# A change to a kernel

A Trainium2 kernel in Tile. Each change is traced through the code before it is run; then its result is given, and at the end why.

## The inputs

From the reference program:

~~~python
D_MODEL = 2048
BATCH = 1
SEQ = 256
DEPTH = 1
RMS_EPS = 1e-6
RWKV_WIDTH = D_MODEL // 2
RWKV_HEAD = 64
RWKV_HEADS = RWKV_WIDTH // RWKV_HEAD
DECAY_RANK = 64
AAA_RANK = 64
GATE_RANK = 160
RWKV_GN_EPS = 64e-5
S5_WIDTH = D_MODEL // 2
S5_GROUP = 16
S5_GROUPS = S5_WIDTH // S5_GROUP
S5_STATE = 64
DT_MIN = 1e-3
DT_MAX = 1e-1
N_GROUPS = 4
EXPERTS_PER_GROUP = 8
N_EXPERTS = N_GROUPS * EXPERTS_PER_GROUP
TOP_K_INNER = 2
D_EXPERT = D_MODEL // 4
RWKV_SPLITS = [RWKV_WIDTH, 2 * RWKV_WIDTH, 3 * RWKV_WIDTH, 3 * RWKV_WIDTH + DECAY_RANK, 3 * RWKV_WIDTH + DECAY_RANK + AAA_RANK]
RWKV_COLS = 3 * RWKV_WIDTH + DECAY_RANK + AAA_RANK + GATE_RANK
IN_SPLITS = [RWKV_COLS, RWKV_COLS + S5_WIDTH, RWKV_COLS + S5_WIDTH + D_MODEL]
IN_COLS = RWKV_COLS + S5_WIDTH + 2 * D_MODEL
kernel_name = "hybrid_rwkv7_s5_hmoe_block"
~~~

The reference program's inputs, by name, type and shape:

~~~text
x: float32 [1, 256, 2048]
norm_mix_g: float32 [1, 2048]
w_in: float32 [1, 2048, 8480]
rwkv_mu: float32 [1, 3360]
rwkv_w0: float32 [1, 1024]
rwkv_w_up: float32 [1, 64, 1024]
rwkv_a0: float32 [1, 1024]
rwkv_a_up: float32 [1, 64, 1024]
rwkv_g_up: float32 [1, 160, 1024]
rwkv_k_k: float32 [1, 1024]
rwkv_k_a: float32 [1, 1024]
rwkv_r_k: float32 [1, 16, 64]
rwkv_ln_w: float32 [1, 1024]
rwkv_ln_b: float32 [1, 1024]
rwkv_w_out: float32 [1, 1024, 2048]
s5_lam_re: float32 [1, 64, 64]
s5_lam_im: float32 [1, 64, 64]
s5_log_step: float32 [1, 64]
s5_b_re: float32 [1, 64, 64, 16]
s5_b_im: float32 [1, 64, 64, 16]
s5_c_re: float32 [1, 64, 16, 64]
s5_c_im: float32 [1, 64, 16, 64]
s5_d: float32 [1, 1024]
s5_w_glu_v: float32 [1, 1024, 2048]
s5_w_glu_g: float32 [1, 1024, 2048]
w_out: float32 [1, 2048, 2048]
norm_ffn_g: float32 [1, 2048]
router_group_w: float32 [1, 2048, 4]
router_group_b: float32 [1, 4]
router_expert_w: float32 [1, 2048, 32]
router_expert_b: float32 [1, 32]
moe_w_gate: float32 [1, 32, 2048, 512]
moe_w_up: float32 [1, 32, 2048, 512]
moe_w_down: float32 [1, 32, 512, 2048]
norm_final_g: float32 [2048]
~~~

## The kernel

This version passes the check below. Parts that the changes do not touch are left out, as marked.

~~~python
import math
from contextlib import ExitStack
import concourse.bass as bass
import concourse.tile as tile
from concourse import mybir
from concourse.masks import make_identity
from concourse._compat import with_exitstack
F32 = mybir.dt.float32
F32R = mybir.dt.float32r
I32 = mybir.dt.int32
AF = mybir.ActivationFunctionType
OP = mybir.AluOpType
AX = mybir.AxisListType
PSUM = bass.MemoryType.PSUM
DRAM = bass.MemoryType.DRAM
T = 256
D = 2048
W = 1024
NE = 32
CAP = 64
# ... lines 21 to 33 left out
class Paced:
    def __init__(self, eng, kind, clk):
        self._e, self._k, self._c = eng, kind, clk
# ... lines 37 to 61 left out
_BLOCKS = (["u%d" % j for j in range(8)] + ["lora", "xg"] + [c + str(j) for c in "rkv" for j in range(8)] +
           ["ga%d" % j for j in range(16)] + ["gb%d" % j for j in range(16)])
@with_exitstack
def hybrid_block(ctx: ExitStack, tc: tile.TileContext, x, win, win32, par, lora, gup, sb, sc, wglu, wro, wout,
# ... lines 66 to 68 left out
    cp = ctx.enter_context(tc.tile_pool(name="cp", bufs=1))
    ar = ctx.enter_context(tc.tile_pool(name="ar", bufs=1))
    psA = ctx.enter_context(ExitStack())
    pm = psA.enter_context(tc.tile_pool(name="pm", bufs=1, space=PSUM))
    sf = psA.enter_context(tc.tile_pool(name="sf", bufs=1))
    sw = psA.enter_context(tc.tile_pool(name="sw", bufs=1))
# ... lines 75 to 171 stand in the diff
        act.copy(hi, src)
        dve.tensor_tensor(lo, src, hi.bitcast(F32), op=OP.subtract)
    hv = Halves()
    def mm3(ps, w, a, start, stop):
        for i, (x_, y_) in enumerate(((0, 0), (0, 1), (1, 0))):
            pe.matmul(ps, lhsT=w[x_], rhs=a[y_], start=start and i == 0, stop=stop and i == 2)
# ... lines 178 to 191 stand in the diff
    mask = cp.tile([128, 2, 128], F32, name="mask")
    dve.tensor_scalar(mask[:, 0], jp, 0.0, None, op0=OP.is_gt)
    dve.tensor_scalar(mask[:, 1], jp, 0.0, None, op0=OP.is_ge)
    bones = cp.tile([128, 128], F32, name="bones")
# ... lines 196 to 212 left out
    dve.tensor_scalar(om_mu, P("mu", 0, 27), -1.0, 1.0, op0=OP.mult, op1=OP.add)
# ... lines 214 to 222 left out
    def hk(k):
        return [t[k // 8][:, (k % 8) * 256:(k % 8 + 1) * 256] for t in hT]
    ps = psd()
# ... lines 226 to 233 left out
    xs, rr = [], []
    for i in range(2):
        sq = slot("sq")
        ss = stile([128, 1], "ss", 4)
        act.activation(sq, xt[i], AF.Square, accum_out=ss)
        xs.append(sq)
        rr.append(ss)
    for i in range(2):
        r = rstd(rr[i], c_rms, 1.0 / D)
        for g in range(4):
            cs = slice(g * 512, (g + 1) * 512)
            dve.tensor_scalar(xs[i][:, cs], xt[i][:, cs], r, None, op0=OP.mult)
    hr = slot("hr")
    for g in range(4):
        for i in range(2):
            ps = psd()
            for j in range(4):
                pe.transpose(ps[:, j * 128:(j + 1) * 128], xs[i][:, (4 * g + j) * 128:(4 * g + j + 1) * 128], ident)
            w_ = hr[:, (g % 2 * 2 + i) * 512:(g % 2 * 2 + i + 1) * 512].rearrange("p (j t) -> p j t", j=4)
            dve.tensor_mul(w_, ps.rearrange("p (j t) -> p j t", j=4),
                           P("mixg", 4 * g, 4)[:, :, None].to_broadcast([128, 4, 128]))
            o = 4 * g % 8 * T
# ... lines 256 to 274 stand in the diff
        nc.gpsimd.dma_start(Bt, sb)
        Cc = slot("Cc")
        nc.gpsimd.dma_start(Cc, sc)
        c = {n: stile([128, 32], "c5" + n, 1) for n in
             ("step", "re", "th", "rho", "fh", "fl", "f", "t0", "t1", "t2", "cs", "sn", "kr", "ki")}
        act.activation(c["step"], P("lst", 0, 32), AF.Exp)
        yield 0
        lre, lim = P("lre", 0, 32), P("lim", 0, 32)
# ... lines 283 to 298 left out
        dve.tensor_mul(c["cs"], c["cs"], c["rho"])
        dve.tensor_scalar(c["cs"], c["cs"], 1.0, None, op0=OP.subtract)
# ... lines 301 to 332 left out
        dve.tensor_mul(CINv, Cv[:, 0], kib)
        yield 0
# ... lines 335 to 340 stand in the diff
        def tables(q):
            if q % 2 == 0:
                pairs[q // 2] = slot("s5e")
            o = (q % 2) * 3 * T
            E = pairs[q // 2][:, o:o + 3 * T].rearrange("p (a t) -> p a t", a=3)
            act.activation(E[:, 0], iot, AF.Copy, scale=c["fh"][:, q:q + 1])
# ... lines 347 to 390 left out
        while ("u", 0) not in done:
            yield "wait"
        bus = {0: bu_of(0)}
        prods, yps = {}, {}
        for q in range(32):
# ... lines 396 to 398 left out
            if q + 1 < 32:
                while ("u", (q + 1) // 4) not in done:
# ... lines 401 to 408 stand in the diff
            yield 0
            step_tables()
            if q % 4 == 0:
# ... lines 412 to 417 stand in the diff
            dve.tensor_tensor_scan(V2[:, :T], rho, V1[:, :T], 0.0, op0=OP.mult, op1=OP.add)
            dve.tensor_tensor_scan(V2[:, T:], rho, V1[:, T:], 0.0, op0=OP.mult, op1=OP.add)
# ... lines 420 to 433 stand in the diff
            act.activation(St["u"][:, hs], St["u"][:, hs], AF.Gelu_apprx_tanh)
            yield 0
# ... lines 436 to 441 stand in the diff
        pool.dma_start(lor, lora)
        RK, VB = St["rk", hf], St["vb", hf]
        r_, k_ = RK[:, :1024], RK[:, 1024:]
        v_, bo = VB[:, :1024], VB[:, 1024:]
        col = lambda n, b: P(n, 4 * hf + b)
# ... lines 447 to 463 left out
        for b in B4:
            for i, (dst, bias) in enumerate(((s_, "w0"), (a_, "a0"))):
# ... lines 466 to 468 left out
                act.activation(blk(dst, b), ps[:, :T], AF.Sigmoid, bias=col(bias, b))
            ps = psd()
# ... lines 471 to 476 stand in the diff
        for m in range(8):
            dve.tensor_tensor_scan(IP[:, m], ones, s_[:, m * 128:(m + 1) * 128], 0.0, op0=OP.mult, op1=OP.add)
        fac = stile([128, 4], "fac")
        mid = stile([128, 8, 1], "mid")
# ... lines 481 to 485 left out
        act.activation(PP, IP, AF.Exp, scale=-C0)
        act.activation(IP, IP, AF.Exp, scale=C0)
        sfac = stile([128, 4], "sfac")
        act.activation(sfac, fac, AF.Exp, scale=-C0)
        act.activation(mid, mid, AF.Exp, scale=C0)
# ... lines 491 to 507 left out
        dve.tensor_mul(m8(BK[:, 1024:]), m8(k1), IP)
        yield 0
# ... lines 510 to 515 stand in the diff
            ps = psd()
            for b in B4:
                pe.transpose(ps[:, b * 128:(b + 1) * 128], src[:, b * T + c * 128:b * T + c * 128 + 128], ident)
            act.copy(TM[:, i * 512:(i + 1) * 512], ps)
# ... lines 520 to 522 left out
        for b in B4:
            rkb = stile([128, 128], "rkb")
            dve.tensor_scalar(rkb, bones, col("rk", b), None, op0=OP.mult)
            ps = psd()
# ... lines 527 to 532 stand in the diff
        def score(o, b, c, hp, ki, a):
            pr = slice(64 * hp, 64 * hp + 64)
            lh = BK[pr, ki * 1024 + (2 * b + c) * 128:ki * 1024 + (2 * b + c + 1) * 128]
            rh = ar4[pr, 2 * b + c, a]
# ... lines 537 to 549 left out
        def upto(dst, c):
# ... lines 551 to 563 left out
        for bb in range(4):
            pr = slice(32 * bb, 32 * bb + 32)
# ... lines 566 to 577 left out
        for s in range(31):
            n, w = s + 1, 31 - s
            tv = tm[:, :n * w].rearrange("p (a b) -> p a b", a=n)
            dve.tensor_mul(tv, A3[:, s:s + 1, s + 1:].to_broadcast([64, n, w]),
                           T3[:, 0:n, s:s + 1].to_broadcast([64, n, w]))
# ... lines 583 to 596 stand in the diff
            m_of = lambda h: (c * 2 + h % 2) * 4 + h // 2
            mat = lambda X, h: X[:, m_of(h) * 128:(m_of(h) + 1) * 128]
# ... lines 599 to 604 stand in the diff
                pe.matmul(Gp[:, 64 * h:64 * h + 64], lhsT=mat(KA, h), rhs=VT[c][:, 64 * h:64 * h + 64],
                          start=(h == 0), stop=False, skip_group_check=True)
            if c:
# ... lines 608 to 615 stand in the diff
                pr = slice(32 * bb, 32 * bb + 32)
                act.copy(Gs[pr], Gp[pr])
                yield
                for h in range(8):
                    pe.matmul(Up[pr, 64 * h:64 * h + 64], lhsT=TL[pr, m_of(h)], rhs=Gs[pr, 64 * h:64 * h + 64],
                              start=(h == 0), stop=True, skip_group_check=True)
# ... lines 622 to 628 left out
            if c == 0:
# ... lines 630 to 635 left out
                for hp in range(2):
                    pr = slice(64 * hp, 64 * hp + 64)
# ... lines 638 to 640 left out
            for b in B4:
                yo = yp[:, 128 * b:128 * b + 128]
                for hp in range(2):
# ... lines 644 to 646 left out
                    pe.matmul(o, lhsT=U[:, hs], rhs=rv(h, 0), start=True, stop=False, skip_group_check=True)
                    pe.matmul(o, lhsT=VT[c][:, hs], rhs=rv(h, 1), start=False, stop=not c,
                              skip_group_check=True)
                if c:
                    pe.matmul(yo, lhsT=Sb[:, b], rhs=ar4[:, 2 * b + c, 1], start=False, stop=True,
# ... lines 652 to 658 stand in the diff
        q1 = slot("gn")[:, :1024]
        gut = slot("gu")
# ... lines 661 to 683 left out
        for b in B4:
            ps = psd()
            pe.matmul(ps[:, :T], lhsT=gu1[:, bcol(b)], rhs=St["xg1"], start=True, stop=False)
            pe.matmul(ps[:, :T], lhsT=gu2[:, bcol(b)], rhs=St["xg2"], start=False, stop=True)
            dve.tensor_add(blk(YY, b), blk(YY, b), blk(bo, b))
# ... lines 689 to 694 stand in the diff
        yield from rwkv(0)
        yield from rwkv(1)
    def shift(dst, ps, mcol, M=128):
        mu = P("mu", mcol)[:M]
        act.activation(dst, ps[:M, :T], AF.Copy, scale=om_mu[:M, mcol:mcol + 1])
        dve.scalar_tensor_tensor(dst[:, 1:], ps[:M, :T - 1], mu, dst[:, 1:], op0=OP.mult, op1=OP.add)
    sg = [[None, None], [None, None]]
    sgj = lambda i, j: sg[i][j // 8][:, (j % 8) * T:(j % 8 + 1) * T]
    def front():
# ... lines 704 to 710 left out
        ps = yield from proj()
# ... lines 712 to 717 left out
        ps = yield from proj()
# ... lines 719 to 721 left out
        ps = yield from proj(32)
        shift(xg2, ps, 26, 32)
        act.activation(xg2, xg2, AF.Sigmoid)
# ... lines 725 to 730 stand in the diff
                    ps = yield from proj()
                    shift(t[:, o + b * T:o + (b + 1) * T], ps, 8 * ti + 4 * hf + b)
                    yield
            St["rk", hf], St["vb", hf] = RK, VB
            dbg("rk%d" % hf, RK, [128, 2048])
            done.add(("v", hf))
# ... lines 737 to 742 stand in the diff
                if j % 8 == 7:
                    g = sg[i][j // 8]
                    act.activation(g, g, AF.Sigmoid)
                yield
# ... lines 747 to 772 stand in the diff
        Y = (slot("Yh", F32R), slot("Yl", F32R))
# ... lines 774 to 795 stand in the diff
            d = next(sd)
        except StopIteration:
            alive = False
# ... lines 799 to 821 stand in the diff
    dve.tensor_mul(rwt, rwt, P("ffng", 0, 16)[:, :, None].to_broadcast([128, 16, 36]))
    ssp = cp.tile([128, 2, 4], F32, name="ssp")
    pl = psd()
    for n in range(4):
# ... lines 826 to 831 stand in the diff
                    a = [t[:, i * 128:(i + 1) * 128] for t in mix(k)]
                    wk = [t[:, kk * 512:(kk + 1) * 512] for t in w]
                    for x_, y_ in ((0, 0), (0, 1), (1, 0)):
                        pe.matmul(pss[i], lhsT=a[x_], rhs=wk[y_], start=(k == 0 and x_ + y_ == 0),
                                  stop=(k == 15 and x_ == 1))
        for i in range(2):
# ... lines 838 to 856 stand in the diff
    psB = ctx.enter_context(ExitStack())
    pq = psB.enter_context(tc.tile_pool(name="pq", bufs=1, space=PSUM))
    pools[0] = psB.enter_context(tc.tile_pool(name="sB", bufs=1))
    def pst(tag, bufs, shape=(128, 512)):
        cnt[0] += 1
# ... lines 862 to 874 stand in the diff
    def first_max(src, w, nm):
        m = R(nm + "m", [1])
        dve.tensor_reduce(m, src, axis=AX.X, op=OP.max)
        eq = R(nm + "e", [w])
        dve.tensor_tensor(eq, src, m.to_broadcast([128, 2, w]), op=OP.is_lt)
        dve.scalar_tensor_tensor(eq, eq, 100.0, iot[:, None, 0:w].to_broadcast([128, 2, w]), op0=OP.mult, op1=OP.add)
        ix = R(nm + "i", [1])
        dve.tensor_reduce(ix, eq, axis=AX.X, op=OP.min)
        oh = R(nm + "o", [w])
# ... lines 884 to 890 left out
    gs = R("gs", [1])
    dve.tensor_reduce(gs, ge, axis=AX.X, op=OP.add)
# ... lines 893 to 895 left out
    for g in range(4):
        for i in range(2):
            src = lg[:, i, 4 + 8 * g:12 + 8 * g]
# ... lines 899 to 913 left out
    w2 = R("w2", [1])
    dve.tensor_mul(w2, w1, e2)
    asg = R("asg", [32])
    gts = R("gts", [32])
# ... lines 918 to 934 left out
    pos = R("pos", [32])
    dve.scalar_tensor_tensor(pos, pp[:, 0:64].rearrange("p (i e) -> p i e", i=2), 1.0, asg, op0=OP.add, op1=OP.mult)
    dve.tensor_scalar(pos, pos, 1.0, None, op0=OP.subtract)
    dbg("pos", pos, [128, 64])
    ovf = R("ovf", [32])
    dve.scalar_tensor_tensor(ovf, pos, float(CAP), gts, op0=OP.is_ge, op1=OP.mult)
    ov1 = R("ov1", [32])
    dve.tensor_scalar(ov1, pos, float(CAP), None, op0=OP.is_ge)
    ov2 = cp.tile([128, 1], F32, name="ov2")
    dve.tensor_reduce(ov2, ov1, axis=AX.XY, op=OP.max)
    pov = pst("tr", 2)
    pe.matmul(pov[:, 0:1], lhsT=onesm, rhs=ov2, start=True, stop=True)
    ovn = cp.tile([128, 1], F32, name="ovn")
# ... lines 948 to 997 stand in the diff
    for _ in gather(0):
        pass
    gq = iter(())
    sq_ = iter(())
    for e in range(NE):
        if e % 4 == 0 and e // 4 + 1 < NE // 4:
# ... lines 1004 to 1014 stand in the diff
                    for hh in range(2):
                        pe.matmul(gu[64 * hh:64 * hh + 64, ti * 256:(ti + 1) * 256], lhsT=lh(k),
                                  rhs=wt[:, kk * 512 + hh * 256:kk * 512 + (hh + 1) * 256],
                                  start=(k == 0 and ti == 0), stop=(k == 15), skip_group_check=True)
# ... lines 1019 to 1026 stand in the diff
        hps = pst("tr", 2)
        for j in range(2):
            pe.transpose(hps[:, j * 128:(j + 1) * 128], hd[:, j * 128:(j + 1) * 128], ident)
        hT_ = stile([128, 256], "hT_")
# ... lines 1031 to 1090 stand in the diff
        sq = slot("sq")
        ss = stile([128, 1], "ss", 4)
        act.activation(sq, acc[i], AF.Square, accum_out=ss)
        r = rstd(ss, c_rms, 1.0 / D)
        for n in range(2):
            cs = slice(n * 1024, (n + 1) * 1024)
            dve.scalar_tensor_tensor(sq[:, cs], acc[i][:, cs], r, fg[:, cs], op0=OP.mult, op1=OP.mult)
            nc.sync.dma_start(out[i * 128:(i + 1) * 128, cs], sq[:, cs])
def _lay_out(inputs):
    import numpy as np
    f = {k: np.asarray(v) for k, v in inputs.items()}
    win = f["w_in"][0].reshape(16, 128, 8480)
    r0, k0, v0, lo, xg, u0, ga, gb = 0, 1024, 2048, 3072, 3200, 3360, 4384, 6432
# ... lines 1104 to 1109 left out
    w32 = win[:, :, 3328:3360].transpose(1, 0, 2).reshape(128, 512)
    col = lambda a: a.reshape(-1, 128).T
    mu = f["rwkv_mu"][0]
# ... lines 1113 to 1122 left out
    lora = np.concatenate([f["rwkv_w_up"][0], f["rwkv_a_up"][0]], axis=0)
# ... lines 1124 to 1132 left out
    wglu = gl_.reshape(2, 8, 128, 16, 128).transpose(3, 2, 0, 1, 4).reshape(16, 128, 2048)
    wro = f["rwkv_w_out"][0].reshape(8, 128, 8, 2, 128).transpose(2, 1, 3, 0, 4).reshape(8, 128, 2048)
    rwm = np.concatenate([f["router_group_w"][0], f["router_expert_w"][0]], axis=1)
    rbm = np.concatenate([f["router_group_b"][0], f["router_expert_b"][0]])[None]
    return dict(x=f["x"][0], win=W1.reshape(66, 128, 2048), win32=w32, par=par, lora=lora, gup=f["rwkv_g_up"][0],
                sb=sb.reshape(128, 2048), sc=scm.reshape(128, 2048), wglu=wglu, wro=wro, wout=f["w_out"][0],
                rw=rwm.reshape(16, 128, 36).transpose(1, 0, 2), rb=rbm, mg=f["moe_w_gate"][0], mu_=f["moe_w_up"][0],
                md=f["moe_w_down"][0], fing=f["norm_final_g"][None])
_OUTS = [((T, D), "float32")]
def kernel(**inputs):
# ... lines 1143 to 1153 left out
    shape, dtype = _OUTS[0]
# ... lines 1155 to 1159 left out
~~~

## The check

Each version is built for the chip and then run in the instruction-level simulator with its race detector on. The run must end, and the outputs must be finite and agree with the reference within bounds. A version can fail by a data race, a semaphore race, a deadlock, NaN or inf, wrong values, a read of memory that it has not written, or a refusal by the build. The simulator fills memory that was never written with NaN and refuses most reads of bytes that still belong to an earlier tile. Tile gives a tile its slot at its first write; tiles of one tag take their slots in the order in which the code first writes them, while other ready work may be reordered; a deadlock over slots is found when the kernel is built.

## Change 1, to the kernel above

~~~diff
--- before.py
+++ after.py
@@ -75,97 +75,103 @@
     pools = [sf]
     dr = ctx.enter_context(tc.tile_pool(name="dr", bufs=1, space=DRAM))
     cnt = [0]
-    NA = 19
-    NW = 3
+    NA, NB, NW = 18, 4, 3
+    live = [0]
     def dbg(name, ap, shape):
         if DBG is not None:
             DBG(nc, name, ap, shape)
     def slot(name, dtype=F32):
         cnt[0] += 1
+        live[0] += 1
+        assert live[0] <= NA, name
         dbg("alloc", f"{name}_{cnt[0]}", None)
         return ar.tile([128, 2048], dtype, tag="a", bufs=NA, name=f"{name}_{cnt[0]}")
+    def half(name, dtype=F32):
+        cnt[0] += 1
+        return ar.tile([128, 1024], dtype, tag="b", bufs=NB, name=f"{name}_{cnt[0]}")
+    def free(n=1):
+        live[0] -= n
+    def room(n):
+        return live[0] + n <= NA
     def stile(shape, tag, bufs=2, dtype=F32):
         cnt[0] += 1
         return pools[0].tile(shape, dtype, tag=tag, bufs=bufs, name=f"{tag}_{cnt[0]}")
     clk = {"pe": 0.0, "dve": 0.0, "act": 0.0}
     act, dve, pe = Paced(nc.scalar, "act", clk), Paced(nc.vector, "dve", clk), Paced(nc.tensor, "pe", clk)
     pool = nc.gpsimd
-    class Stream:
-        def __init__(self):
-            self.src, self.key, self.tiles = [], {}, {}
-            self.issued = 0
-            self.depth = 2
-        def add(self, key, dst, src):
-            self.key[key] = len(self.src)
-            self.src.append((dst, src))
-        def issue(self, upto):
-            while self.issued < min(upto, len(self.src)):
-                t = slot("wt")
-                view, src = self.src[self.issued]
-                nc.sync.dma_start(view(t), src)
-                self.tiles[self.issued] = t
-                self.issued += 1
-        def get(self, key):
-            i = self.key[key]
-            self.issue(i + self.depth)
-            return self.tiles.pop(i)
-    ws = Stream()
-    flat = lambda t: t
-    v3 = lambda a: (lambda t: t.rearrange("p (a b) -> p a b", a=a))
     halves = []
     rkv = lambda hf: ["%s%d" % (c, 4 * hf + j) for c in "rkv" for j in range(4)]
     blocks = lambda c, n: ["%s%d" % (c, j) for j in range(n)]
-    for n in (blocks("u", 8) + ["lora", "xg", "w32"] + rkv(0) + blocks("gb", 16) + rkv(1) + blocks("ga", 16) +
-              blocks("glu", 16) + blocks("ro", 8)):
+    SEGS = (blocks("u", 8) + ["lora", "xg", "w32"], rkv(0), blocks("gb", 16), rkv(1), blocks("ga", 16),
+            blocks("glu", 16), blocks("ro", 8))
+    for n in sum(SEGS, []):
         if n == "w32":
-            ws.add(n, lambda t: t[:, :512], win32)
-            halves.append((n, 0, 512))
+            halves.append((win32, 512))
             continue
-        ws.add(n, flat, wglu[int(n[3:])] if n[:3] == "glu" else wro[int(n[2:])] if n[:2] == "ro" else win[_BLOCKS.index(n)])
-        halves += [(n, 0, 1024), (n, 1024, 1024)]
+        w = wglu[int(n[3:])] if n[:3] == "glu" else wro[int(n[2:])] if n[:2] == "ro" else win[_BLOCKS.index(n)]
+        halves += [(w[:, 0:1024], 1024), (w[:, 1024:2048], 1024)]
     for n in range(4):
-        for kg in range(4):
-            ws.add("wo%d_%d" % (n, kg), v3(4),
-                   wout[kg * 512:(kg + 1) * 512, n * 512:(n + 1) * 512].rearrange("(k p) c -> p k c", p=128))
-            halves += [("wo%d_%d" % (n, kg), 0, 1024), ("wo%d_%d" % (n, kg), 1024, 1024)]
+        for kh in range(8):
+            halves.append((wout[kh * 256:(kh + 1) * 256, n * 512:(n + 1) * 512].rearrange("(k p) c -> p k c", p=128), 1024))
+    etiles = []
     for e in range(NE):
         for kg in range(4):
-            for nm, src in (("g", mg), ("u", mu_)):
-                ws.add("m%s%d_%d" % (nm, e, kg), v3(4),
-                       src[e, kg * 512:(kg + 1) * 512, :].rearrange("(k p) c -> p k c", p=128))
+            for src in (mg, mu_):
+                etiles.append((4, src[e, kg * 512:(kg + 1) * 512, :].rearrange("(k p) c -> p k c", p=128)))
         for kg in range(4):
-            ws.add("md%d_%d" % (e, kg), flat, md[e, kg * 128:(kg + 1) * 128, :])
+            etiles.append((1, md[e, kg * 128:(kg + 1) * 128, :]))
+    class Experts:
+        def __init__(self):
+            self.n = self.pos = self.spare = 0
+            self.t = {}
+        def issue(self, upto=10 ** 6, spare=0):
+            while self.n < min(upto, len(etiles)) and room(1 + spare):
+                t = slot("wt")
+                k, src = etiles[self.n]
+                nc.sync.dma_start(t.rearrange("p (k c) -> p k c", k=k) if k > 1 else t, src)
+                self.t[self.n] = t
+                self.n += 1
+        def next(self):
+            self.issue(self.pos + 1)
+            self.pos += 1
+            return self.t.pop(self.pos - 1)
+        def done(self, n):
+            free(n)
+            self.issue(spare=self.spare)
+    xw = Experts()
     class Halves:
         def __init__(self):
-            self.pos = self.nh = self.nl = 0
-            self.hi, self.lo, self.src, self.raw = {}, {}, {}, None
-        def make_hi(self, upto):
-            while self.nh < min(upto, len(halves)):
-                key, o, w = halves[self.nh]
-                if o == 0:
-                    self.raw = ws.get(key)
-                i = self.nh
-                self.src[i] = self.raw[:, o:o + w]
-                t = sw.tile([128, 1024], F32R, tag="wh", bufs=NW + 1, name=f"wh{i}")
-                if w < 1024:
-                    pool.memset(t[:, w:w + 128].bitcast(F32), 0.0)
-                act.copy(t[:, :w], self.src[i])
-                self.hi[i] = t
-                self.nh += 1
-        def make_lo(self, upto):
-            while self.nl < min(upto, self.nh):
-                i = self.nl
-                w = halves[i][2]
-                t = sw.tile([128, 1024], F32R, tag="wl", bufs=NW, name=f"wl{i}")
-                if w < 1024:
-                    pool.memset(t[:, w:w + 128].bitcast(F32), 0.0)
-                dve.tensor_tensor(t[:, :w], self.src.pop(i), self.hi[i].bitcast(F32)[:, :w], op=OP.subtract)
-                self.lo[i] = t
-                self.nl += 1
+            self.pos = self.nd = self.nh = self.nl = 0
+            self.raw, self.hi, self.lo = {}, {}, {}
+        def load(self, upto):
+            while self.nd < min(upto, len(halves)):
+                src, w = halves[self.nd]
+                t = half("wr")
+                d = t[:, :w] if len(src.shape) == 2 else t.rearrange("p (k c) -> p k c", k=2)
+                nc.sync.dma_start(d, src)
+                self.raw[self.nd] = t
+                self.nd += 1
+        def make(self, n, tag, bufs):
+            w = halves[n][1]
+            t = sw.tile([128, 1024], F32R, tag=tag, bufs=bufs, name=f"{tag}{n}")
+            if w < 1024:
+                pool.memset(t[:, w:w + 128].bitcast(F32), 0.0)
+            return t, w
         def next(self):
             i = self.pos
-            self.make_hi(i + NW + 1)
-            self.make_lo(i + NW)
+            while self.nh < min(i + NW + 1, len(halves)):
+                n = self.nh
+                self.load(n + NB - 1)
+                t, w = self.make(n, "wh", NW + 1)
+                act.copy(t[:, :w], self.raw[n][:, :w])
+                self.hi[n] = t
+                self.nh += 1
+            while self.nl < min(i + NW, len(halves)):
+                n = self.nl
+                t, w = self.make(n, "wl", NW)
+                dve.tensor_tensor(t[:, :w], self.raw.pop(n)[:, :w], self.hi[n].bitcast(F32)[:, :w], op=OP.subtract)
+                self.lo[n] = t
+                self.nl += 1
             self.pos += 1
             return self.hi.pop(i), self.lo.pop(i)
     def split(hi, lo, src):
@@ -178,14 +184,14 @@
     xt = [slot("x") for _ in range(2)]
     for i in range(2):
         nc.sync.dma_start(xt[i], x[i * 128:(i + 1) * 128, :])
-    ws.issue(4)
+    hv.load(NB - 1)
     prm = cp.tile([128, NPC], F32, name="prm")
     nc.gpsimd.dma_start(prm, par)
     def P(n, j=0, w=1):
         return prm[:, PC[n] + j:PC[n] + j + w]
     ident = cp.tile([128, 128], F32, name="ident")
     make_identity(nc, ident)
-    jp = cp.tile([128, 128], F32, name="jp")
+    jp = half("jp")[:, :128]
     pool.iota(jp, pattern=[[1, 128]], base=0, channel_multiplier=-1, allow_small_or_imprecise_dtypes=True)
     iot = cp.tile([128, T], F32, name="iot")
     pool.iota(iot, pattern=[[1, T]], base=0, channel_multiplier=0, allow_small_or_imprecise_dtypes=True)
@@ -256,19 +262,28 @@
             hi, lo = (t[g // 2][:, o:o + 4 * T].rearrange("p (j t) -> p j t", j=4)[:, :, i * 128:(i + 1) * 128]
                       for t in hT)
             split(hi, lo, w_)
-    del xt
+    del xt, xs, hr
+    free(5)
     done = set()
     def proj(ncol=128):
         ps = pmm()
-        for i in range(2 if ncol == 128 else 1):
+        if ncol == 32:
             w = hv.next()
-            nk = 1024 // 128 if ncol == 128 else 16
-            for kk in range(nk):
-                k = i * 8 + kk
-                mm3(ps[:, :T], [t[:, kk * ncol:kk * ncol + 128] for t in w], hk(k), k == 0, k == 15)
-            if i == 0 and ncol == 128:
+            for k in range(16):
+                mm3(ps[:, :T], [t[:, k * 32:k * 32 + 128] for t in w], hk(k), k == 0, k == 15)
+                if k == 7:
+                    yield
+            return ps
+        yield from block([hk(k) for k in range(16)], ps)
+        return ps
+    def block(acts, ps):
+        n = len(acts)
+        for k in range(n):
+            if k % 8 == 0:
+                w = hv.next()
+            mm3(ps[:, :T], [t[:, k % 8 * 128:k % 8 * 128 + 128] for t in w], acts[k], k == 0, k == n - 1)
+            if k % 4 == 3 and k < n - 1:
                 yield
-        return ps
     St = {}
     def s5():
         Bt = slot("Bt")
@@ -335,6 +350,7 @@
         dve.tensor_mul(tv, Cv[:, 1], krb)
         yield 0
         dve.scalar_tensor_tensor(CINv, CINv, -1.0, tv, op0=OP.mult, op1=OP.subtract)
+        free(2)
         yield 0
         Btv = Bt.rearrange("p (b a m) -> p b a m", b=8, a=2)
         pairs = {}
@@ -401,8 +417,9 @@
                     yield "wait"
                 bus[q + 1] = bu_of(q + 1)
             E, bu = Es.pop(q), bus.pop(q)
-            wv = slot("s5v")
-            V1, V2, pA, pB = (wv[:, i * 2 * T:(i + 1) * 2 * T] for i in range(4))
+            if q % 2 == 0:
+                wv = slot("s5v")
+            V1, V2 = (wv[:, (q % 2 * 2 + i) * 2 * T:(q % 2 * 2 + i + 1) * 2 * T] for i in range(2))
             b3 = bu.rearrange("p (a t) -> p a t", a=2)
             dve.tensor_mul(V1.rearrange("p (a t) -> p a t", a=2), b3, E[:, 0:1].to_broadcast([128, 2, T]))
             dve.tensor_mul(V2.rearrange("p (a t) -> p a t", a=2), b3, E[:, 1:3])
@@ -412,6 +429,8 @@
                 yps[q // 4] = psd()
             if q:
                 out_of(q - 1, *prods.pop(q - 1), yps[(q - 1) // 4])
+                if q % 2 == 0:
+                    free()
             dve.tensor_sub(V1[:, :T], V1[:, :T], V2[:, T:])
             dve.tensor_sub(V1[:, T:], V1[:, T:], V2[:, :T])
             rho = c["rho"][:, q:q + 1].to_broadcast([128, T])
@@ -420,14 +439,17 @@
             yield 0
             step_tables()
             z3 = V2.rearrange("p (a t) -> p a t", a=2)
-            dve.tensor_mul(pA.rearrange("p (a t) -> p a t", a=2), z3, E[:, 0:1].to_broadcast([128, 2, T]))
-            dve.tensor_mul(pB.rearrange("p (a t) -> p a t", a=2), z3, E[:, 1:3])
-            prods[q] = (pA, pB)
+            dve.tensor_mul(V1.rearrange("p (a t) -> p a t", a=2), z3, E[:, 0:1].to_broadcast([128, 2, T]))
+            dve.tensor_mul(z3, z3, E[:, 1:3])
+            prods[q] = (V1, V2)
+            if q % 2:
+                free()
             if q and q % 4 == 0:
                 skip_of(q // 4 - 1, yps.pop(q // 4 - 1))
             yield 0
         yield
         out_of(31, *prods.pop(31), yps[7])
+        free(3)
         skip_of(7, yps.pop(7))
         for i in range(2):
             hs = slice(i * 1024, (i + 1) * 1024)
@@ -436,6 +458,8 @@
         done.add("z")
     def rwkv(hf):
         while ("v", hf) not in done:
+            yield "wait"
+        while not room(7):
             yield "wait"
         B4 = range(4)
         lor = slot("lor")[:, :1024]
@@ -471,6 +495,7 @@
             pe.matmul(ps[:, :T], lhsT=hsel_t[:, b], rhs=nrm, start=True, stop=True)
             dve.scalar_tensor_tensor(blk(k1, b), blk(k_, b), col("kk", b), ps[:, :T], op0=OP.mult, op1=OP.mult)
             yield 0
+        free()
         PI = slot("PI")
         PP, IP = (PI[:, i * 1024:(i + 1) * 1024].rearrange("p (m t) -> p m t", m=8) for i in range(2))
         ones = cst[:, 4:5].to_broadcast([128, 128])
@@ -510,6 +535,7 @@
         dve.tensor_mul(ar4[:, :, 1], m8(r_), PP)
         yield 0
         dve.tensor_mul(s_, r_, k1)
+        free(3)
         yield 0
         TM = slot("TM")
         for i, (src, c) in enumerate(((v_, 0), (v_, 1), (BK[:, :1024], 0), (BK[:, 1024:], 0))):
@@ -527,6 +553,9 @@
             pe.matmul(ps[:, :T], lhsT=rkb, rhs=blk(s_, b), start=True, stop=True)
             dve.tensor_mul(blk(bo, b), blk(v_, b), ps[:, :T])
             yield 0
+        free()
+        while not room(4):
+            yield "wait"
         psc = [psd(), psd()]
         for p_ in psc:
             dve.memset(p_, 0.0)
@@ -583,14 +612,16 @@
             dve.tensor_add(T3[:, 0:n, s + 1:], T3[:, 0:n, s + 1:], tv)
             yield 0
         pool.dma_start(td, TT)
-        TL = stile([128, 16, 32], "TL", 1)
+        free()
+        ug = slot("ug")
+        U, Gs, Sb = ug[:, 0:512], ug[:, 512:1024], ug[:, 1024:1536].rearrange("p (b t) -> p b t", b=4)
+        TL = ug[:, 1536:].rearrange("p (m t) -> p m t", m=16)
         for bb in range(4):
             pool.dma_start(TL[32 * bb:32 * bb + 32],
                            td.rearrange("(m b) (j t) -> j m b t", b=4, j=32)[:, :, bb, :])
         R = slot("R")
         yield from upto(R, 0)
         YY = v_
-        Sb = stile([128, 4, 128], "Sb", 1)
         pool.memset(Sb, 0.0)
         yield 3.0
         for c in range(2):
@@ -599,6 +630,7 @@
             if c:
                 R = slot("R")
                 yield from upto(R, 1)
+                free()
             rv = lambda h, ki: R[:, ((h % 2) * 8 + (h // 2) * 2 + ki) * 128:((h % 2) * 8 + (h // 2) * 2 + ki + 1) * 128]
             Gp = psd()
             for h in range(8):
@@ -608,8 +640,6 @@
                 for b in B4:
                     pe.matmul(Gp[:, 128 * b:128 * b + 128], lhsT=ar4[:, 2 * b + c, 0], rhs=Sb[:, b],
                               start=False, stop=False, skip_group_check=True)
-            U = stile([128, 512], "U", 1)
-            Gs = stile([128, 512], "Gs", 1)
             pool.memset(U, 0.0)
             Up = psd()
             for bb in range(4):
@@ -652,7 +682,9 @@
                               skip_group_check=True)
             act.copy(YY.rearrange("p (b c t) -> p b c t", b=4, c=2)[:, :, c],
                      yp.rearrange("p (b t) -> p b t", b=4))
+            free()
             yield
+        free(5)
         dbg("y%d" % hf, YY, [128, 1024])
         if hf == 0:
             St["yf"] = slot("Yf")
@@ -689,6 +721,7 @@
             o = (4 * hf + b) * T
             dve.tensor_mul(St["yf"][:, o:o + T], blk(YY, b), ps[:, :T])
             yield 0
+        free(3)
         done.add(("y", hf))
     def side():
         yield from s5()
@@ -725,6 +758,8 @@
         St["xg1"], St["xg2"] = xg1, xg2
         yield
         def rkv(hf):
+            while not room(2):
+                yield "drain"
             RK, VB = slot("RK"), slot("VB")
             for ti, (t, o) in enumerate(((RK, 0), (RK, 1024), (VB, 0))):
                 for b in range(4):
@@ -737,6 +772,8 @@
         def gate(i):
             for j in range(16):
                 if j % 8 == 0:
+                    while not room(1):
+                        yield "drain"
                     sg[i][j // 8] = slot("sg")
                 ps = yield from proj()
                 act.copy(sgj(i, j), ps[:, :T])
@@ -747,26 +784,30 @@
         def glu():
             while "z" not in done:
                 yield "drain"
+            while not room(2):
+                yield "drain"
             z = (slot("zh", F32R), slot("zl", F32R))
             for i in range(2):
                 hs = slice(i * 1024, (i + 1) * 1024)
                 split(z[0][:, hs], z[1][:, hs], St["u"][:, hs])
+            free()
+            zk = [[t[:, k * T:(k + 1) * T] for t in z] for k in range(8)]
             for j in range(16):
                 pv, pg = pmm(), pmm()
-                for ps in (pv, pg):
-                    w = hv.next()
-                    for k in range(8):
-                        mm3(ps[:, :T], [t[:, k * 128:(k + 1) * 128] for t in w],
-                            [t[:, k * T:(k + 1) * T] for t in z], k == 0, k == 7)
-                    yield
+                yield from block(zk, pv)
+                yield
+                yield from block(zk, pg)
                 tg = stile([128, T], "tg")
                 act.activation(tg, pg[:, :T], AF.Sigmoid)
                 dve.tensor_mul(sgj(1, j), sgj(1, j), tg)
                 dve.tensor_mul(sgj(1, j), sgj(1, j), pv[:, :T])
+                yield
+            free(2)
         yield from rkv(0)
         yield from gate(1)
         yield from rkv(1)
         yield from gate(0)
+        free(4)
         yield from glu()
         while ("y", 1) not in done:
             yield "drain"
@@ -774,22 +815,24 @@
         for i in range(2):
             hs = slice(i * 1024, (i + 1) * 1024)
             split(Y[0][:, hs], Y[1][:, hs], St["yf"][:, hs])
+        free()
         mh = [[slot("mix", F32R) for _ in range(2)] for _ in range(2)]
         St["mix"] = lambda k: [t[k // 8][:, (k % 8) * T:(k % 8 + 1) * T] for t in mh]
+        yk = [[t[:, k * T:(k + 1) * T] for t in Y] for k in range(8)]
         for j in range(16):
             ps = pmm()
-            w = hv.next()
-            for k in range(8):
-                mm3(ps[:, :T], [t[:, k * 128:(k + 1) * 128] for t in w], [t[:, k * T:(k + 1) * T] for t in Y],
-                    k == 0, k == 7)
+            for _ in block(yk, ps):
+                pass
             tg = stile([128, T], "tg")
             dve.tensor_mul(tg, sgj(0, j), ps[:, :T])
             dve.tensor_add(tg, tg, sgj(1, j))
             split(*St["mix"](j), tg)
-            yield
-    LAT = 0.4
+            if j == 7:
+                free(2)
+        free(4)
+    LAT, SIDE = 0.4, 2.0
     sd = side()
-    ready, alive = 0.0, True
+    ready, alive, stuck = 0.0, True, 0
     def advance():
         nonlocal ready, alive
         try:
@@ -799,23 +842,26 @@
             return False
         if d == "wait":
             return False
-        ready = 0.0 if d == 0 else max(clk["dve"], clk["act"]) + LAT + (d or 0.0)
+        ready = 0.0 if d == 0 else max(clk.values()) + LAT + (d or 0.0)
         return True
     for tok in front():
         if tok == "drain":
             assert alive
             clk["pe"] = max(clk["pe"], ready, clk["dve"])
-            advance()
+            stuck = 0 if advance() else stuck + 1
+            assert stuck < 50, (live[0], sorted(map(str, done)))
             continue
         for k in ("dve", "act"):
             clk[k] = max(clk[k], clk["pe"] - 2.6)
-        while alive and max(ready, clk["dve"], clk["act"] - 1.0) <= clk["pe"] and advance():
+        lim = clk["pe"] + SIDE
+        while alive and max(ready, clk["dve"], clk["act"] - 1.0) <= clk["pe"] < lim and advance():
             pass
     mix = St["mix"]
     acc = [slot("acc") for _ in range(2)]
     for i in range(2):
         nc.gpsimd.dma_start(acc[i], x[i * 128:(i + 1) * 128, :])
-    rwt = slot("rwt")[:, :576].rearrange("p (k e) -> p k e", k=16)
+    rt = slot("rt")
+    rwt = rt[:, :576].rearrange("p (k e) -> p k e", k=16)
     nc.gpsimd.dma_start(rwt, rw)
     rbt = cp.tile([128, 36], F32, name="rbt")
     nc.gpsimd.dma_start(rbt, rb.to_broadcast([128, 36]))
@@ -826,6 +872,8 @@
         pss = [pmm(), pmm()]
         for kh in range(8):
             w = hv.next()
+            if kh % 3 == 2:
+                xw.issue(xw.n + 1)
             for i in range(2):
                 for kk in range(2):
                     k = 2 * kh + kk
@@ -838,19 +886,18 @@
             ps = pss[i]
             a = acc[i][:, n * 512:(n + 1) * 512]
             dve.tensor_add(a, a, ps)
-            w2 = slot("w2")
-            sq = w2[:, :512]
+            sq = xT = rt[:, 576 + 512 * i:1088 + 512 * i]
             act.activation(sq, a, AF.Square, accum_out=ssp[:, i, n:n + 1])
             pt = psd()
             for j in range(4):
                 pe.transpose(pt[:, j * 128:(j + 1) * 128], a[:, j * 128:(j + 1) * 128], ident)
-            xT = w2[:, 512:1024]
             act.copy(xT, pt)
             for j in range(4):
                 pe.matmul(pl[:, i * 36:(i + 1) * 36], lhsT=xT[:, j * 128:(j + 1) * 128], rhs=rwt[:, 4 * n + j],
                           start=(n == 0 and i == 0 and j == 0), stop=(n == 3 and j == 3), skip_group_check=True)
     for i in range(2):
         dbg("x2_%d" % i, acc[i], [128, 2048])
+    free(4)
     psA.close()
     St.clear()
     del mix
@@ -862,13 +909,16 @@
         return pq.tile(list(shape), F32, tag=tag, bufs=bufs, name=f"{tag}_{cnt[0]}")
     rsx = []
     lg = cp.tile([128, 2, 36], F32, name="lg")
-    xn = [slot("xn") for _ in range(2)]
+    xn = [[slot("xn", F32R) for _ in range(2)] for _ in range(2)]
     for i in range(2):
         ss = stile([128, 1], "ss", 4)
         dve.tensor_reduce(ss, ssp[:, i], axis=AX.X, op=OP.add)
         r = rstd(ss, c_rms, 1.0 / D)
         dve.scalar_tensor_tensor(lg[:, i], pl[:, i * 36:(i + 1) * 36], r, rbt, op0=OP.mult, op1=OP.add)
-        act.activation(xn[i], acc[i], AF.Copy, scale=r)
+        act.activation(xn[i][0], acc[i], AF.Copy, scale=r)
+        dve.scalar_tensor_tensor(xn[i][1], acc[i], r, xn[i][0].bitcast(F32), op0=OP.mult, op1=OP.subtract)
+    free()
+    xw.issue(spare=2)
     dbg("lg", lg, [128, 72])
     R = lambda n, w: cp.tile([128, 2] + list(w), F32, name="ro_" + n)
     io8 = iot[:, None, 0:8]
@@ -948,50 +998,61 @@
     dve.tensor_scalar(ovn, pov[:, 0:1], 0.0, float(NE), op0=OP.is_gt, op1=OP.mult)
     ovi = cp.tile([128, 1], I32, name="ovi")
     dve.tensor_copy(ovi, ovn)
-    ws.depth = NA - 10
+    ovd = dr.tile([NE, 128, 2], F32, name="ovd")
+    pool.dma_start(ovd.rearrange("e p i -> p i e"), ovf)
     G4 = {}
     def gather(b):
+        while not room(2):
+            yield
+        xw.spare = 0
         xg = [slot("xg") for _ in range(2)]
-        oh = [stile([128, 4, CAP], "oh%d" % i) for i in range(2)]
-        og = [stile([128, 4, CAP], "og%d" % i) for i in range(2)]
-        ogT = stile([128, 4, T], "ogT")
+        oh = [stile([128, 4, CAP], "oh%d" % i, 2, F32R) for i in range(2)]
+        ogT = stile([128, 4, T], "ogT", 2, F32R)
+        gs = stile([128, 4], "gs")
         for i in range(2):
             pb = pos[:, i, 4 * b:4 * b + 4][:, :, None].to_broadcast([128, 4, CAP])
-            gb = gts[:, i, 4 * b:4 * b + 4][:, :, None].to_broadcast([128, 4, CAP])
             dve.tensor_tensor(oh[i], iot[:, None, 0:CAP].to_broadcast([128, 4, CAP]), pb, op=OP.is_equal)
-            dve.tensor_mul(og[i], oh[i], gb)
-        G4[b] = (xg, ogT)
+        G4[b] = (xg, ogT, gs)
         yield
         for d2 in range(8):
             ps = pst("tr", 2)
             for dd in range(2):
                 d = 2 * d2 + dd
                 for i in range(2):
-                    pe.matmul(ps[:, dd * 256:(dd + 1) * 256], lhsT=xn[i][:, d * 128:(d + 1) * 128],
-                              rhs=oh[i].rearrange("p a b -> p (a b)"), start=(i == 0), stop=(i == 1))
+                    for x_ in range(2):
+                        pe.matmul(ps[:, dd * 256:(dd + 1) * 256], lhsT=xn[i][x_][:, d * 128:(d + 1) * 128],
+                                  rhs=oh[i].rearrange("p a b -> p (a b)"), start=(i + x_ == 0), stop=(i + x_ == 2))
             for dd in range(2):
                 d = 2 * d2 + dd
                 act.activation(xg[d // 8][:, (d % 8) * 256:(d % 8 + 1) * 256], ps[:, dd * 256:(dd + 1) * 256],
                                AF.Copy, scale=P("ffng", d))
             yield
+        ps = pst("tr", 2)
+        for e in range(4):
+            for hh in range(2):
+                for i in range(2):
+                    pe.matmul(ps[64 * hh:64 * hh + 64, e:e + 1], lhsT=oh[i].bitcast(F32)[:, e],
+                              rhs=gts[:, i, 4 * b + e:4 * b + e + 1], start=(i == 0 and e == 0), stop=(i == 1),
+                              skip_group_check=True)
+        dve.tensor_copy(gs, ps[:, 0:4])
+        yield
         for e in range(4):
             ps = pst("tr", 2)
             for i in range(2):
-                for hh in range(2):
-                    pass
-                pe.transpose(ps[:CAP, i * 128:(i + 1) * 128], og[i][:, e], ident)
+                pe.transpose(ps[:CAP, i * 128:(i + 1) * 128], oh[i].bitcast(F32)[:, e], ident)
             for hh in range(2):
                 act.copy(ogT[64 * hh:64 * hh + 64, e], ps[:CAP, :T])
             yield
     def scatter(e, ys):
         ogT = G4[e // 4][1]
-        for hh in range(2):
-            pr = slice(64 * hh, 64 * hh + 64)
-            for n in range(2):
-                for i in range(2):
+        for i in range(2):
+            for hh in range(2):
+                pr = slice(64 * hh, 64 * hh + 64)
+                for n in range(2):
                     ps = pst("sc", 2)
-                    pe.matmul(ps, lhsT=ogT[pr, e % 4, i * 128:(i + 1) * 128], rhs=ys[pr, n * 512:(n + 1) * 512],
-                              start=True, stop=True)
+                    for x_ in range(2):
+                        pe.matmul(ps, lhsT=ogT[pr, e % 4, i * 128:(i + 1) * 128],
+                                  rhs=ys[x_][pr, n * 512:(n + 1) * 512], start=(x_ == 0), stop=(x_ == 1))
                     a = acc[i][:, hh * 1024 + n * 512:hh * 1024 + (n + 1) * 512]
                     dve.tensor_add(a, a, ps)
                     yield
@@ -1004,11 +1065,13 @@
             for _ in gq:
                 pass
             gq = gather(e // 4 + 1)
-        xg = G4[e // 4][0]
+            xw.spare = 2
+        xw.issue(spare=xw.spare)
+        xg, _, gs = G4[e // 4]
         lh = lambda k: xg[k // 8][:, (k % 8) * 256 + (e % 4) * 64:(k % 8) * 256 + (e % 4) * 64 + 64]
         gu = pst("gu", 2)
         for kg in range(4):
-            wg_, wu_ = ws.get("mg%d_%d" % (e, kg)), ws.get("mu%d_%d" % (e, kg))
+            wg_, wu_ = xw.next(), xw.next()
             for kk in range(4):
                 k = 4 * kg + kk
                 for ti, wt in enumerate((wg_, wu_)):
@@ -1019,8 +1082,11 @@
                 next(sq_, None) if kk % 2 else None
                 if kk == 3:
                     next(gq, None)
+            xw.done(2)
         for _ in sq_:
             pass
+        if e % 4 == 3:
+            free(2)
         hd = stile([128, 256], "hd")
         act.activation(hd, gu[:, 0:256], AF.Silu)
         dve.tensor_mul(hd, hd, gu[:, 256:512])
@@ -1031,60 +1097,64 @@
         act.copy(hT_, hps[:, 0:256])
         yps = [pst("y", 2) for _ in range(2)]
         for kg in range(4):
-            wd = ws.get("md%d_%d" % (e, kg))
+            wd = xw.next()
             lt = hT_[:, (kg % 2) * 128 + (kg // 2) * 64:(kg % 2) * 128 + (kg // 2) * 64 + 64]
             for n in range(2):
                 for hh in range(2):
                     pe.matmul(yps[n][64 * hh:64 * hh + 64], lhsT=lt,
                               rhs=wd[:, hh * 1024 + n * 512:hh * 1024 + (n + 1) * 512],
                               start=(kg == 0), stop=(kg == 3), skip_group_check=True)
-        ys = stile([128, 1024], "ys")
+            xw.done(1)
+        ys = [half("ys", F32R) for _ in range(2)]
+        g = gs[:, e % 4:e % 4 + 1]
         for n in range(2):
-            act.copy(ys[:, n * 512:(n + 1) * 512], yps[n])
+            cs = slice(n * 512, (n + 1) * 512)
+            act.activation(ys[0][:, cs], yps[n], AF.Copy, scale=g)
+            dve.scalar_tensor_tensor(ys[1][:, cs], yps[n], g, ys[0].bitcast(F32)[:, cs], op0=OP.mult, op1=OP.subtract)
         sq_ = scatter(e, ys)
     for _ in sq_:
         pass
-    psB.close()
-    ovd = dr.tile([NE, 128, 2], F32, name="ovd")
-    pool.dma_start(ovd.rearrange("e p i -> p i e"), ovf)
     nov = nc.values_load(ovi[0:1, 0:1], min_val=0, max_val=NE)
-    with tc.tile_pool(name="po", bufs=1, space=PSUM) as po, tc.tile_pool(name="sC", bufs=1) as sC:
-        pools[0] = sC
-        with tc.If(nov > 0):
-            h2 = [slot("h2") for _ in range(2)]
-            for d in range(16):
-                ps = po.tile([128, 256], F32, tag="tr", bufs=2, name=f"otr{d}")
-                for i in range(2):
-                    pe.transpose(ps[:, i * 128:(i + 1) * 128], xn[i][:, d * 128:(d + 1) * 128], ident)
-                act.activation(h2[d // 8][:, (d % 8) * 256:(d % 8 + 1) * 256], ps, AF.Copy, scale=P("ffng", d))
-        with tc.For_i(0, nov, 1) as ev:
-            gt = stile([128, 2], "ogt", 1)
-            nc.sync.dma_start(gt, ovd[bass.ds(ev, 1)].rearrange("e p i -> p (e i)"))
-            hid = slot("ohid")
-            for f in range(4):
-                pgu = po.tile([128, 512], F32, tag="gu", bufs=2, name=f"opg{f}")
-                for ti, src in enumerate((mg, mu_)):
-                    wt = slot("owt")
-                    nc.sync.dma_start(wt.rearrange("p (k c) -> p k c", k=16),
-                                      src[bass.ds(ev, 1)].rearrange("e (k p) c -> p (e k) c", p=128)[:, :, f * 128:(f + 1) * 128])
-                    for k in range(16):
-                        pe.matmul(pgu[:, ti * 256:(ti + 1) * 256], lhsT=wt[:, k * 128:(k + 1) * 128],
-                                  rhs=h2[k // 8][:, (k % 8) * 256:(k % 8 + 1) * 256], start=(k == 0), stop=(k == 15))
-                hf_ = hid[:, f * 256:(f + 1) * 256]
-                act.activation(hf_, pgu[:, 0:256], AF.Silu)
-                dve.tensor_mul(hf_, hf_, pgu[:, 256:512])
-            wd = [slot("owd") for _ in range(4)]
-            for f in range(4):
-                nc.sync.dma_start(wd[f], md[bass.ds(ev, 1)].rearrange("e (f p) c -> p (e f) c", p=128)[:, f, :])
+    with tc.If(nov > 0):
+        h2 = [slot("h2") for _ in range(2)]
+        for d in range(16):
+            ps = pst("tr", 2)
             for i in range(2):
-                for n in range(4):
-                    ps = po.tile([128, 512], F32, tag="oy", bufs=2, name=f"oy{i}{n}")
-                    for f in range(4):
-                        pe.matmul(ps, lhsT=hid[:, f * 256 + i * 128:f * 256 + i * 128 + 128],
-                                  rhs=wd[f][:, n * 512:(n + 1) * 512], start=(f == 0), stop=(f == 3))
-                    a = acc[i][:, n * 512:(n + 1) * 512]
-                    dve.scalar_tensor_tensor(a, ps, gt[:, i:i + 1], a, op0=OP.mult, op1=OP.add)
-    pools[0] = ctx.enter_context(tc.tile_pool(name="sD", bufs=1))
+                for x_ in range(2):
+                    pe.matmul(ps[:, i * 128:(i + 1) * 128], lhsT=xn[i][x_].bitcast(F32)[:, d * 128:(d + 1) * 128],
+                              rhs=ident, start=(x_ == 0), stop=(x_ == 1))
+            act.activation(h2[d // 8][:, (d % 8) * 256:(d % 8 + 1) * 256], ps[:, :256], AF.Copy, scale=P("ffng", d))
+    free(4)
+    with tc.For_i(0, nov, 1) as ev:
+        gt = stile([128, 2], "ogt", 1)
+        nc.sync.dma_start(gt, ovd[bass.ds(ev, 1)].rearrange("e p i -> p (e i)"))
+        hid = slot("ohid")
+        for f in range(4):
+            pgu = pst("gu", 2)
+            for ti, src in enumerate((mg, mu_)):
+                wt = slot("owt")
+                free()
+                nc.sync.dma_start(wt.rearrange("p (k c) -> p k c", k=16),
+                                  src[bass.ds(ev, 1)].rearrange("e (k p) c -> p (e k) c", p=128)[:, :, f * 128:(f + 1) * 128])
+                for k in range(16):
+                    pe.matmul(pgu[:, ti * 256:(ti + 1) * 256], lhsT=wt[:, k * 128:(k + 1) * 128],
+                              rhs=h2[k // 8][:, (k % 8) * 256:(k % 8 + 1) * 256], start=(k == 0), stop=(k == 15))
+            hf_ = hid[:, f * 256:(f + 1) * 256]
+            act.activation(hf_, pgu[:, 0:256], AF.Silu)
+            dve.tensor_mul(hf_, hf_, pgu[:, 256:512])
+        wd = [slot("owd") for _ in range(4)]
+        for f in range(4):
+            nc.sync.dma_start(wd[f], md[bass.ds(ev, 1)].rearrange("e (f p) c -> p (e f) c", p=128)[:, f, :])
+        for i in range(2):
+            for n in range(4):
+                ps = pst("sc", 2)
+                for f in range(4):
+                    pe.matmul(ps, lhsT=hid[:, f * 256 + i * 128:f * 256 + i * 128 + 128],
+                              rhs=wd[f][:, n * 512:(n + 1) * 512], start=(f == 0), stop=(f == 3))
+                a = acc[i][:, n * 512:(n + 1) * 512]
+                dve.scalar_tensor_tensor(a, ps, gt[:, i:i + 1], a, op0=OP.mult, op1=OP.add)
+        free(5)
+    free(2)
     fg = slot("fg")
     nc.sync.dma_start(fg, fing.to_broadcast([128, D]))
     for i in range(2):
~~~

### Trace

1. Hunks in order.
 - Setup: tag "a" drops from 19 to 18 slots. New tag "b" has 4 slots of 4 KiB. `live`/`free`/`room` count slots while the code is emitted. `Stream` is replaced by `Experts` (whole tiles) and `Halves.load` ("wr" halves).
 - `jp` moves to tag "b".
 - `proj`/`block` are refactored.
 - s5: one `wv` serves two q, and the products are written in place.
 - rwkv: room checks are added; U, Gs, Sb and TL move into slot `ug`.
 - front, gate, glu and output: room checks and frees.
 - Driver: `SIDE` limit and `stuck` assert.
 - Output projection: `sq = xT` inside `rt`.
 - xn, oh, ogT, ys become F32R; the gate moves from og to `gs`.
 - Overflow: uses pq and sB, with `ovd` written earlier.

2. Space. Tag "a" shrinks 8 KiB and "b" adds 16 KiB. In phase A, U, Gs, Sb and TL (2 KiB each) and jp (0.5 KiB) go: net -0.5 KiB. In phase B, og (4 KiB) and ys (8 KiB) go against +8 KiB net in the arena: smaller. PSUM in pq: tr, gu, y, sc with two bufs each make 8 banks, and the overflow code uses only those tags.

3. Can the "b" tag lock up? First writes are wr0, wr1, wr2, jp. First `next()`: n=0 does load(3), nothing. n=1 does load(4), so wr3 is the fifth tile. n=2 brings wr4, n=3 brings wr5. These wait for jp's printed mask readers, or for lo0, lo1, lo2, which are emitted later in the call. lo0 needs only wr0, hi0 and a "wl" slot, lo2 only wr2 and hi2; none needs wr3 or above. hi0..hi3 fit 4 slots, lo0..lo2 fit 3. In a middle call i, load reaches i+5 and raw i+2 awaits its lo: four tiles. At the end both loops clip to `len(halves)`. No cycle. Left-out lines 196 to 212 may read jp.

4. Weight order. `wout[kh * 256...]` with k=2, c=512 equals the old half of a four-k tile. glu: pv takes the first half, pg the second. ro: 16 halves for 16 j. proj(32) reads to column 15*32+128=608, and memset covers 512..639. The contents agree.

5. s5 products. q even uses columns 0..1023 of wv, q odd 1024..2047. V1 is overwritten after the scans have read it, and `tensor_mul(z3, z3, E[:, 1:3])` runs after V1 was made from z3. out_of(q-1) reads the other half at q odd, or the previous wv at q even, where `free()` follows it. The last wv, Bt and one more go in `free(3)` after out_of(31). Two wv slots at most are live.

6. `ug`. Columns 0:512 U, 512:1024 Gs, 1024:1536 Sb, 1536:2048 TL (16*32=512). TL is written on all four 32-partition blocks before use, Sb and U by memset. For c=1 the memset of U meets c=0's readers in the same tile, an overlap that Tile orders.

7. Does the room accounting trip `assert live[0] <= NA` or `stuck < 50`? Base: hT 4, u 1, RK/VB(0) 2, sg(1) 2 makes 9; with rwkv's 7 it is 16; RK/VB(1) makes 18. gate(0) may take slots while rwkv has not yet allocated all 7. The check in rwkv is not a reservation, so this place stays exposed; the rwkv slots stand partly in left-out lines, and its true peak cannot be formed. If rwkv sits at room(4) holding about 3, gate(0) passes at 11+3, both sg go in, and `free(4)` of hT then leaves 9+3, room enough. No circular wait shows.

8. Output stage. `if j == 7: free(2)` might seem to free Y early; it matches sg[0][0] and sg[1][0], whose last reads are at j=7. The final `free(4)` covers Y and the other sg. The kh%3==2 issues give 8 expert tiles: mix 4 + acc 2 + rt 1 + 8 = 15.

9. `rt`: columns 576..1087 and 1088..1599 hold sq then xT for i=0, 1, clear of rwt in 0..575. act writes sq, then xT; the next n's write overlaps reads by PE that Tile orders.

10. Expert slots. After xn: acc 2, wt 8, xn 4, rt freed: 14. `issue(spare=2)` goes to 16, gather(0) to 18. At e=0 spare=2: kg=0's next(gq) finds no room, `done(2)` leaves 16 and issues nothing, kg=1's call takes xg. So one call is lost. Does gather(7), made at e=24 and never drained before e=28, finish? It needs 1 lost + 1 + 8 + 1 + 4 = 15 calls, and experts 24..27 give 16. The work precedes the fifteenth yield, so ogT for e%4=3 is written. One call to spare. Prefetch depth of at least 8 keeps `t.pop` from missing. `for _ in gq` at e=4 meets a finished or roomy generator.

11. gs matmuls. Output rows 64hh..64hh+63, column e. `start=(i == 0 and e == 0)` for each hh: the Trainium skill on PSUM says first_mm clears the bank only on the quadrants written, so hh=0 clears quadrants 0-1 and hh=1 clears 2-3. Columns 1..3 find clear bits and overwrite at i=0, then add at i=1. All 128 rows of columns 0..3 are written before the tensor_copy. Gate rows match ys rows 64hh+slot; an empty slot gives 0.

12. Gather accumulation: (i,x) = 00 start, 01, 10, 11 stop. oh is 0/1, exact in F32R. ys hi plus lo, both written as F32R by act and dve, use one g. The dve instruction has one PSUM tensor input. Scatter: start at x_=0, stop at x_=1; each "sc" bank is reused only after the add has read it, which also orders the row tiles. acc sees the same pieces in another order.

13. ys tiles: two per expert on 4 slots; scatter(e) is drained before ys(e+2) is written, by `for _ in sq_`. Good.

14. Overflow: ovd is written once outside the loop. h2 is made as xnᵀ by hi and lo matmuls against ident, two groups one after the other in one bank, so the second start clears only a finished group's bits. Live: 6+2, minus 4, plus hid, one owt, wd 4: far below 18. gt is in sB, which stays open.

15. Weighing. The nearest to a fault is the unreserved room in rwkv (a build assertion) and left-out slot counts; neither follows from printed lines. The riskiest new access is the ogT read for e=31, closed by 15 calls needed out of 16. The forecast is that the version should pass.

Verdict before the run: it passes the check (chance of passing: 72 in 100).

### Result

The version passed the check.

## Why change 1 passed

A near version deadlocked:

~~~text
DeadlockException: Deadlock detected!
Tile jp_7_93 (needed by I-94, InstIota from kernel.py::195) is waiting for a slot of tag 'b' of pool 'ar' (bufs=4); all of that tag's slots are held by wr_3_78, wr_4_80, wr_5_82, wr_6_84.
If the tiles on a line above must be live at the same time, raise bufs= for their tag or give some of them another tag.
  line 1226, in kernel: with _tile.TileContext(nc) as tc:
~~~

From that version to this one:

~~~diff
--- before.py
+++ after.py
@@ -185,5 +185,5 @@
     for i in range(2):
         nc.sync.dma_start(xt[i], x[i * 128:(i + 1) * 128, :])
-    hv.load(NB)
+    hv.load(NB - 1)
     prm = cp.tile([128, NPC], F32, name="prm")
     nc.gpsimd.dma_start(prm, par)
~~~

Tag `b` has `NB` = 4 slots. At start-up `hv.load(NB - 1)` first-writes three `wr` halves, and `jp = half("jp")[:, :128]` then takes the fourth slot, which `pool.iota(jp, ...)` fills.

The near version differs only in `hv.load(NB)`. Its four loads hold every slot. The message says so: `jp_7_93` waits while `wr_3_78`, `wr_4_80`, `wr_5_82` and `wr_6_84` hold the tag. The halves are released only after the hi copies and lo subtractions in `Halves.next`, which is first called after the mask setup that reads `jp`. Likely those vector subtractions stand behind the mask operations that need `jp`; the message names the tiles but not this leg.

The rule comes from the stated build behaviour and the message: tiles of one tag take slots in the order of first write, and one whose slot is never released deadlocks the build.

In the passing version the later loads stay safe. Call 0 of `next` reaches `load(6)`: `wr` halves 3, 4 and 5 can reuse the slots of `jp` and of raw halves 0 and 1, and neither lo 0 nor lo 1 needs those later loads. A middle call i holds raw i+2 to i+5, which is four tiles.

On a chip. No chip run of this version is shown, and a pass in the simulator leaves that open.

The trace in hindsight. Step 3 decided it: "First writes are wr0, wr1, wr2, jp", then a queue of later halves that need only `jp`'s readers and early lo pieces. Its counts recompute. It did not say that one more initial load would block `jp`, and step 15 named the unreserved room in `rwkv` as nearest to a fault and the `ogT` read as the riskiest new access instead; its 15 of 16 calls recompute too.

Step 3 rested partly on left-out lines for readers of `jp`, step 5 on "one more" freed slot, and step 7 on the unprinted slot peak of `rwkv`. The pass settles the doubt in step 7: neither `assert live[0] <= NA` nor `assert stuck < 50` fired.

To carry over. When a small tile moves into a tag that prefetched tiles share, count the prefetches first-written before it: if they fill `bufs` and their releasing reads come only in code after that tile's use, the build can deadlock.
